# Two transformer layers: differential, gated linear and memory attention, convolutional gated FFN

A Trainium2 kernel in Tile, and a series of changes to it. Each change is traced through the code, then its result is given.

Activations and weights are split into a rounded float32r part `hi` and a remainder `lo`, and each projection product is three PE matmuls accumulated in a PSUM bank. Weight pieces arrive by DMA in `raw` tiles, are split by ACT and DVE into `whi`/`wlo` tiles with five slots each, and are taken in plan order by `weights`. PE runs in program order throughout, and `Filler` interleaves projection matmuls with the attention work. The FFN down projection combines seven block products per column half, with operand sums made by Pool in `make_sum` and `middle`, and ACT, DVE and Pool follow program order inside `down` and, with SP, in the `ini` block. Slot releases and tracked data dependences order most of the rest.

## The inputs

The reference program's inputs, by name, type and shape:

~~~text
x: float32 [1, 512, 1024]
mem: float32 [1, 256, 1024]
rel_bias: float32 [32, 6]
attn_norm: float32 [2, 1024]
ffn_norm: float32 [2, 1024]
mem_norm: float32 [2, 1024]
w_in_diff: float32 [1, 1024, 2560]
diff_qk_norm: float32 [1, 2, 64]
diff_lambda: float32 [1, 4, 64]
diff_out_norm: float32 [1, 128]
w_in_gla: float32 [1, 1024, 2576]
gla_gate_w: float32 [1, 16, 384]
gla_gate_b: float32 [1, 384]
gla_out_norm: float32 [1, 192]
w_mem_kv: float32 [2, 1024, 512]
mem_qk_norm: float32 [2, 2, 64]
w_out: float32 [2, 1024, 1024]
w_up: float32 [2, 1024, 5632]
conv_w: float32 [2, 3, 5632]
conv_b: float32 [2, 5632]
w_down: float32 [2, 2816, 1024]
~~~

## The kernel

This version passes the check below. Parts that the changes do not touch are left out, as marked.

~~~python
import math
from bisect import bisect
from collections import deque
from contextlib import ExitStack
from itertools import cycle
import concourse.bass as bass
import concourse.tile as tile
from concourse import mybir
from concourse._compat import with_exitstack
F32 = mybir.dt.float32
F32R = mybir.dt.float32r
I32 = mybir.dt.int32
AF = mybir.ActivationFunctionType
ALU = mybir.AluOpType
AX = mybir.AxisListType
PSUM = bass.MemoryType.PSUM
DRAM = bass.MemoryType.DRAM
D = 1024
S = 512
KT = D // 128
NB = S // 128
MEM = 256
DFF = 2816
NJ = 2 * DFF // 128
EPS = 1e-6
LAM_INIT = 0.8 - 0.6 * math.exp(-0.3 * 0)
WTILE = 1024
GROUPS = (3, 4, 4)
XS = 36
WB = 5
RAWS = 6
DOWN = ((0, "a11"), (0, "s1"), (0, "a12"), (0, "s2"), (0, "s4"), (0, "s3"), (1, "a11"), (0, "a22"),
        (1, "s1"), (1, "s2"), (1, "a12"), (1, "s3"), (1, "s4"), (1, "a22"))
STEPS, FILL = (8, 14, 20, 26), (3.2, 2.5, 1.2, 0.8, 1.3)
K8 = tuple(range(KT))
C4 = tuple(range(4))
PASS = ([[(c, (0, 1, 2)) for c in C4], [(c, (3, 6, 7, 4, 5)) for c in C4]],
        [[(c, (0, 1, 2, 6, 7)) for c in (0, 1, 2)] + [(3, (0, 1, 2))],
         [(c, (3, 4, 5)) for c in (0, 1, 2)] + [(3, (6, 7, 3, 4, 5))]])
def _ffn():
    steps, q = [], 0
    for i, nq in enumerate(GROUPS):
        steps += [("up", t) for t in range(2 * q + (i > 0), 2 * (q + nq) + (i + 1 < len(GROUPS)))]
        steps.append(("down", i))
        q += nq
    return steps
def _pieces():
    plan = []
    def piece(key, name, i, ks, *ranges):
        plan.append((key, name, i, ks, ranges))
    for l in range(2):
# ... lines 52 to 92 left out
    def __init__(self):
        self.q = deque()
        self.credit = 0.0
    def add(self, cost, fn):
        self.q.append((cost, fn))
    def mark(self, name):
        self.q.append((0.0, name))
    def _pop(self):
        cost, fn = self.q.popleft()
        if isinstance(fn, str):
            return fn
        fn()
        self.credit -= cost
        return None
    def fill(self, us):
        self.credit = min(self.credit, 0.0) + us
        while self.q and (self.credit > 0 or isinstance(self.q[0][1], str)):
            self._pop()
    def need(self, name):
        if any(fn == name for _, fn in self.q):
            credit = self.credit
            while self._pop() != name:
                pass
            self.credit = credit
    def flush(self):
        while self.q:
            self._pop()
        self.credit = 0.0
@with_exitstack
def trunk(ctx, tc, head_d, x_t, mem_t, wpack, cols_a_d, cols_d, conv_d, gate_d, rel_bias, diff_lambda, consts, onehot, out):
    nc = tc.nc
    mm = nc.tensor.matmul
    V, A, G = nc.vector, nc.scalar, nc.gpsimd
    perm = ctx.enter_context(tc.tile_pool(name="perm", bufs=1))
    xs = ctx.enter_context(tc.tile_pool(name="xs", bufs=1))
    wp = ctx.enter_context(tc.tile_pool(name="wp", bufs=2))
    cp = ctx.enter_context(tc.tile_pool(name="cp", bufs=4))
    ps = ctx.enter_context(tc.tile_pool(name="ps", bufs=2, space=PSUM))
    dr = ctx.enter_context(tc.tile_pool(name="dr", bufs=1, space=DRAM))
    ctx.enter_context(tc.manual_schedule(engines={mybir.EngineType.PE}))
    def bank(tag):
        return ps.tile([128, 512], F32, name=f"ps_{tag}", tag=tag)
    def xtile():
        return xs.tile([128, S], F32, name="xt", tag="xs", bufs=XS)
    def split_tiles(pool=None, tag="xs", bufs=XS):
        pool = pool or xs
        return (pool.tile([128, S], F32R, name=tag + "h", tag=tag, bufs=bufs),
                pool.tile([128, S], F32R, name=tag + "l", tag=tag, bufs=bufs))
    def small(name, bufs=None):
        return cp.tile([128, 16], F32, name=name, tag=name, bufs=bufs)
    def blk(b, w=128):
        return slice(w * b, w * b + w)
    C = perm.tile([128, 768], F32, name="C")
    ident, U, BEU = C[:, 0:128], C[:, 128:256], C[:, 256:384]
    MP, MF = C[:, 384:512].bitcast(I32), C[:, 512:640].bitcast(I32)
    ones = C[:, 640:768]
    eps = perm.tile([128, 1], F32, name="eps")
    V.memset(eps, EPS)
    def transpose(dst, src):
        n = src.shape[0]
        nc.tensor.transpose(dst, src, ident[:n, :n])
    def tables(name):
        tc.keep_in_program_order(A.preload_act_table_set(name))
    def newton(v, y, t):
        V.tensor_mul(t, y, y)
        V.scalar_tensor_tensor(t, t, -0.5, v, op0=ALU.mult, op1=ALU.mult)
        V.scalar_tensor_tensor(y, t, 1.5, y, op0=ALU.add, op1=ALU.mult)
    def rsqrt(src, n, inv, on_dve=False, y=None):
        v, t = small("rs_v")[:, :n], small("rs_t")[:, :n]
        y = small("rs_y")[:, :n] if y is None else y
# ... lines 163 to 174 left out
    at = [0]
    def split_weights(c, raw, hi, lo, pin=False):
        ins = A.copy(hi[:, c], raw[:, c])
        if pin:
            tc.keep_in_program_order(ins)
        V.tensor_sub(lo[:, c], raw[:, c], hi[:, c].bitcast(F32))
    def raw_tile():
        return wp.tile([128, WTILE], F32, name="raw", tag="raw", bufs=RAWS)
    def load_raw(raw, n):
        nc.sync.dma_start(raw[:, :n], wpack[at[0], :, :n])
        at[0] += 1
        return raw
    wsums = {}
    def make_sum(key, todo):
        n, name = 256 * GROUPS[key[2]], key[4]
        r = wsums.setdefault(key[:4], {})
        v = lambda t: r[t][:, :n]
        if name == "a11":
            for t in ("a11", "s3", "a22", "a12"):
                r[t] = load_raw(raw_tile(), n)
            r["s1"], r["s2"] = raw_tile(), raw_tile()
            G.tensor_add(v("s1"), v("s3"), v("a22"))
            G.tensor_sub(v("s2"), v("s1"), v("a11"))
            G.tensor_sub(v("s3"), v("a11"), v("s3"))
        if name == "s4":
            r["s4"] = r["a12"]
            G.tensor_sub(v("s4"), v("s4"), v("s2"))
        hi, lo = (wp.tile([128, WTILE], F32R, name=t, tag=t, bufs=WB) for t in ("whi", "wlo"))
        split_weights(slice(0, n), r[name], hi, lo)
        return hi, lo
    def make_piece(raws=None, between=None):
        key = plan[len(made)][0]
        if key[0] == "d":
            made.append(make_sum(key, blocks[len(made)]))
            return
        parts = []
        for i, (_, _, kk, _, w) in enumerate(blocks[len(made)]):
            n = len(kk)
            raw = load_raw(raw_tile(), n * w) if raws is None else raws[i]
            hi, lo = (wp.tile([128, WTILE], F32R, name=t, tag=t, bufs=WB) for t in ("whi", "wlo"))
            if between is not None and i == 3:
                between()
            split_weights(slice(0, n * w), raw, hi, lo, len(made) == 2)
            parts += [(hi[:, blk(j, w)], lo[:, blk(j, w)]) for j in range(n)]
        made.append(parts)
    used = [0]
    def prefetch(i):
        size = lambda j: 1 if plan[j][0][0] == "d" else len(blocks[j])
        by_block = plan[i][0][0] in "ud"
        while len(made) <= i or (len(made) < len(plan) and (
                sum(map(size, range(i, len(made) + 1))) <= WB if by_block else len(made) < i + 2)):
            make_piece()
    def weights(key, more=True):
        i = used[0]
        assert plan[i][0] == key, (plan[i][0], key)
        if more:
            prefetch(i)
        used[0] += 1
        parts, made[i] = made[i], None
        return parts
    def split(hi, lo, src, gain):
        A.activation(hi, src, AF.Copy, scale=gain)
        V.scalar_tensor_tensor(lo, src, gain, hi.bitcast(F32), op0=ALU.mult, op1=ALU.subtract)
    F = Filler()
    def gemm(sh, sl, nb, key, w, evac, hook=None):
        got, open_ = [], {}
        def unit(b, k0, k1):
            if not got:
                got.extend(weights(key))
            if k0 == 0:
                open_[b] = bank("mm")[:, :w]
            p = open_[b]
            for k in range(k0, k1):
# ... lines 248 to 250 left out
                mm(p, sl[k][:, blk(b)], hi, start=False, stop=k == KT - 1)
            if k1 == KT:
                if hook is not None and b == 0:
                    hook()
                evac(b, open_.pop(b))
        for b in range(nb):
            for k in range(0, KT, 2):
                F.add(6 * w / 2370.0, lambda b=b, k=k: unit(b, k, k + 2))
    def product(p, parts, n, pairs, ids=None):
        ids = range(len(parts)) if ids is None else ids
        first, last = (ids[0], ids[-1]) if len(ids) == len(parts) else (0, len(parts) - 1)
        for i in ids:
            (hi, lo), (bh, bl) = parts[i], pairs[i]
            mm(p, hi[:, blk(n)], bh, start=i == first, stop=False)
            mm(p, hi[:, blk(n)], bl, start=False, stop=False)
            mm(p, lo[:, blk(n)], bh, start=False, stop=i == last)
    xT = [None] * KT
    xh, xl = [None] * KT, [None] * KT
    xres = dr.tile([KT, 128, S], F32, name="xres")
    bias_d = dr.tile([6, 640], F32, name="bias_d")
    cols_a = perm.tile([128, 32], F32, name="cols_a")
    cols = perm.tile([128, 26], F32, name="cols")
    cv = [perm.tile([128, 4, NJ], F32, name=f"cv{l}") for l in range(2)]
    gw = perm.tile([96, 384], F32, name="gw")
    nlam = perm.tile([128, 1], F32, name="nlam")
    kmT = [perm.tile([128, 2, MEM], F32, name=f"kmT{l}") for l in range(2)]
    vm = [perm.tile([128, 2, MEM], F32, name=f"vm{l}") for l in range(2)]
    r_x = perm.tile([128, 3, 4], F32, name="r_x")
    r_mem = perm.tile([128, 2], F32, name="r_mem")
    def col(i, t=cols):
        return t[:, i:i + 1]
    c_attn = lambda l, k: col(8 * l + k, cols_a)
    c_mem = lambda l, k: col(16 + 8 * l + k, cols_a)
    c_ffn = lambda l, k: col(8 * l + k)
# ... lines 285 to 288 left out
    c_go = lambda t: col(23 + t)
    def group_norm(pool, y, nb, ng, d, on_dve=False):
        ss = small("ss")
        for b in range(0, nb, 2):
            sq = xtile()[:, :2 * ng * d]
            A.activation(sq, y[:, b:b + 2].rearrange("p b n -> p (b n)"), AF.Square)
            V.reduce_sum(ss[:, b * ng:(b + 2) * ng], sq.rearrange("p (g d) -> p g d", d=d), axis=AX.X)
        r = rsqrt(ss[:, :nb * ng], nb * ng, 1.0 / d, on_dve)
        yv = y.rearrange("p b (g d) -> p (b g) d", d=d)
        V.tensor_mul(yv, yv, r.unsqueeze(2).to_broadcast([128, nb * ng, d]))
    def bias_rows(rb, oh, bs):
        for c in (slice(0, 512), slice(512, 640)):
            n = c.stop - c.start
            p = bank("lg")
            mm(p[:6, :n], rb, oh[:, c], start=True, stop=True)
            V.tensor_copy(bs[c.start // 512], p[:6, :n])
    def lam(lv, lp):
        l2 = small("l2")[:, :2]
        lv4 = lv.rearrange("p (a c b) -> p a c b", a=2, c=2)
        V.tensor_mul(lp, lv4[:, :, 0], lv4[:, :, 1])
        V.reduce_sum(l2, lp, axis=AX.X)
        A.activation(l2, l2, AF.Exp)
        V.scalar_tensor_tensor(nlam, l2[:, 1:2], -LAM_INIT, l2[:, 0:1], op0=ALU.add, op1=ALU.subtract)
    tables("natural_log_exp_and_others")
    memT = [xtile() for _ in range(4)]
    first = [bank("mm"), bank("mm"), bank("sm"), bank("sm")]
    def squares(src, acc):
        sq = xtile()
        A.activation(sq, src, AF.Square)
        if acc[0] is not None:
            V.tensor_add(sq, sq, acc[0])
        acc[0] = sq
    def token_rsqrt(tag, sq, nb, y, on_dve=False):
        p = bank(tag)
        for b in range(nb):
            mm(p[:, b:b + 1], sq[:, blk(b)], ones[:, 0:1], start=True, stop=True)
        return rsqrt(p[:, :nb], nb, 1.0 / D, on_dve, y=y)
    def small_vectors():
        for c in (c_dq, c_mq(0), c_mq(1)):
            V.tensor_scalar_mul(c, c, 0.125)
        V.tensor_scalar_mul(c_do, c_do, 1.0 - LAM_INIT)
        for t in range(3):
            V.tensor_scalar_mul(c_go(t), c_go(t), 0.5)
        lam(lv, xtile()[:, 0:128].rearrange("p (a b) -> p a b", a=2))
    E = mybir.EngineType
    load = nc.sync.dma_start
    with tc.tile_pool(name="ini", bufs=1) as ip, tc.manual_schedule(engines={E.Activation, E.DVE, E.Pool, E.SP}):
        idle = ip.tile([128, 512], F32, name="idle")
        rb = ip.tile([32, 6], F32, name="rb")
        oh = ip.tile([32, 640], F32, name="oh")
        bs = xtile()[:6], xtile()[:6, :128]
        lv = xtile()[:, :256]
        G.memset(idle, 0.0)
        p = bank("tp")
        for n in (512, 320):
            mm(p[:, :n], idle[:, 0:128], idle[:, :n], start=True, stop=True)
        raws = [ip.tile([128, WTILE], F32, name=f"raw{i}") for i in range(4)]
        A.dma_start(raws[0][:, blk(0, S)], wpack[0, :, blk(0, S)])
        head = ip.tile([128, 32 + S], F32, name="head")
        for c in (slice(0, 32 + S // 2), slice(32 + S // 2, 32 + S)):
            load(head[:, c], head_d[:, c])
        xT[0] = head[:, 32:]
        for k in range(1, KT):
            xT[k] = xtile()
            load(xT[k], x_t[k])
            load(raws[k // 2][:, blk(k % 2, S)], wpack[k // 2, :, blk(k % 2, S)])
        load(cols_a, cols_a_d)
# ... lines 356 to 358 left out
        load(oh, onehot)
        second = [load_raw(raw_tile(), WTILE) for _ in range(3)]
        load(cols, cols_d)
        load(lv, diff_lambda[0].rearrange("a b -> (a b)").partition_broadcast(128))
        parts, acc, split_w = [], [None], [None]
        made.append(parts)
        def operands(k):
            if k % 2 == 0:
                split_w[0] = [wp.tile([128, WTILE], F32R, name=n, tag=n, bufs=WB) for n in ("whi", "wlo")]
# ... lines 368 to 409 left out
    def mem_squares():
        for i in range(4):
            squares(memT[i], mem_acc)
        sq = mem_acc[0]
        V.tensor_add(sq[:, 0:256], sq[:, 0:256], sq[:, 256:512])
    def mem_kv(l):
        hs, ls = [None] * KT, [None] * KT
        km = [None]
        def operands():
            if l == 0:
                mem_squares()
            km[0] = xtile().rearrange("p (b n) -> p b n", b=2)
            for k in range(KT):
                if k % 2 == 0:
                    mh, ml = split_tiles()
                c = blk(k % 2, 256)
                hs[k], ls[k] = mh[:, c], ml[:, c]
                split(hs[k], ls[k], memT[k // 2][:, c], c_mem(l, k))
        def ev(b, p):
            A.activation(km[0][:, b], p[:, :256], AF.Copy, scale=r_mem[:, b:b + 1])
            A.activation(vm[l][:, b], p[:, 256:], AF.Copy, scale=r_mem[:, b:b + 1])
        def keys():
            F.need(f"kv{l}")
            p = bank("lg")
            for hp in range(2):
                for b in range(2):
                    transpose(p[:, 256 * hp + 128 * b:256 * hp + 128 * b + 128], km[0][:, b, blk(hp)])
            A.activation(kmT[l].rearrange("p a b -> p (a b)"), p, AF.Copy, scale=c_mk(l))
        gemm(hs, ls, 2, ("kv", l), 512, ev,
             (lambda: token_rsqrt("lg", mem_acc[0], 2, r_mem)) if l == 0 else None)
        F.add(0.0, lambda: group_norm(None, km[0], 2, 4, 64))
        F.mark(f"kv{l}")
        return operands, keys
    class MemAttn:
        def __init__(self, pool, l, qm, mix, on_dve):
            self.pool, self.l, self.qm, self.mix, self.on_dve = pool, l, qm, mix, on_dve
            self.live = {}
        def norm(self):
            group_norm(self.pool, self.qm, NB, 4, 64, self.on_dve)
        def queries(self):
            self.qT = [xtile() for _ in range(2)]
            for hp in range(2):
                p = bank("tp")
                for b in range(NB):
                    transpose(p[:, blk(b)], self.qm[:, b, blk(hp)])
                A.activation(self.qT[hp], p, AF.Copy, scale=c_mq(self.l))
        def logits(self, b):
            sm, rc = small("smm")[:, :4], small("rcm")[:, :4]
            pl = bank("lg"), bank("lg")
            for hp in range(2):
                for j in range(2):
                    hh = blk(j, 64)
                    mm(pl[j][:, blk(hp, 256)], self.qT[hp][hh, blk(b)], kmT[self.l][hh, hp], start=True, stop=True)
            for j in range(2):
                nm = small("nmm")
                V.tensor_reduce(nm[:, :2], pl[j].rearrange("p (a b) -> p a b", a=2), axis=AX.X, op=ALU.max,
                                negate=True)
                pe = xtile()
# ... lines 468 to 474 left out
        def turn(self, u):
            pe = self.live[u]
            pt = bank("tp")
            for t in range(4):
                transpose(pt[:, blk(t)], pe[:, blk(t)])
            pT = xtile()
            (V.tensor_copy if self.l or u % 2 == 0 else A.copy)(pT, pt)
            self.live[u] = pT
# ... lines 483 to 496 left out
    def diff_layer(pool, mix, acc):
        r = r_x[:, 0]
        qm = pool.tile([128, NB, MEM], F32, name="qm", bufs=1)
        v0 = pool.tile([128, NB, 256], F32, name="v0", bufs=1)
        v12 = pool.tile([128, NB, 512], F32, name="v12", bufs=1)
        vs = [v0, v12[:, :, 0:256], v12[:, :, 256:512]]
        qk = {}
        def halves(d0, d1):
            def ev(b, p):
                A.activation(d0[:, b], p[:, :256], AF.Copy, scale=r[:, b:b + 1])
                A.activation(d1[:, b], p[:, 256:], AF.Copy, scale=r[:, b:b + 1])
            return ev
        def project_qk(pr):
            qk[pr] = (pool.tile([128, NB, 256], F32, name="qs", bufs=1),
                      pool.tile([128, NB, 256], F32, name="ks", bufs=1))
            gemm(xh, xl, NB, ("qk", pr), 512, halves(*qk[pr]))
            F.mark(f"qk{pr}")
        heads = {}
        def norms(pr, i):
            F.need(f"qk{pr}")
            group_norm(pool, qk[pr][i], NB, 4, 64)
        def prepare(h):
            pr, j = divmod(h, 2)
            t2 = []
            for src, g, nm in zip(qk[pr], (c_dq, c_dk), ("qT", "kT")):
                dst = pool.tile([128, S], F32, name=nm, bufs=3)
# ... lines 523 to 527 left out
            sm = cp.tile([128, 16], F32, name="smd", tag="smd")
# ... lines 529 to 531 left out
        def logits(u):
            h, i = divmod(u, 4)
            H = heads[h]
            nk = 128 * (i + 1)
            s2, nm, rc = H["s2"], H["nm"], H["rc"]
            if i == 0:
                bt = H["bt"] = pool.tile([128, S], F32, name="bt", bufs=2)
# ... lines 539 to 548 left out
            for m in range(2):
# ... lines 550 to 552 left out
                V.tensor_tensor_reduce(
                    out=em[:, :nk], in0=pl[:, :nk], in1=H["bt"][:, 127 + 128 * i::-1], scale=-1.0,
                    scalar=1e38, op0=ALU.add, op1=ALU.min, accum_out=n1)
                A.activation(em[:, :nk], em[:, :nk], AF.Exp, scale=-1.0, bias=n1,
                             accum_out=s2[:, m, i:i + 1])
                e.append(em)
            V.reciprocal(rc[:, 2 * i:2 * i + 1], s2[:, 1, i:i + 1])
            V.tensor_scalar(rc[:, 2 * i + 1:2 * i + 2], rc[:, 2 * i:2 * i + 1],
                            s2[:, 0, i:i + 1], nlam, op0=ALU.mult, op1=ALU.mult)
            V.scalar_tensor_tensor(e[1][:, :nk], e[1][:, :nk], rc[:, 2 * i + 1:2 * i + 2],
                                   e[0][:, :nk], op0=ALU.mult, op1=ALU.add)
            live[u] = e[1]
        def turn(u):
            i = u % 4
            nk = 128 * (i + 1)
            pt = bank("tp")
            for kb in range(i + 1):
                transpose(pt[:, blk(kb)], live[u][:, blk(kb)])
            wT = xtile()
            A.copy(wT[:, :nk], pt[:, :nk])
            live[u] = wT
        def values(u):
            h, i = divmod(u, 4)
            H = heads[h]
            if i == 0:
                F.need(f"v{h // 2}")
                H["po"] = bank("sm")
            po, wT = H["po"], live.pop(u)
            for kb in range(i + 1):
                mm(po[:, blk(i)], wT[:, blk(kb)], H["v"][:, kb, blk(H["j"])], start=kb == 0, stop=kb == i)
            if i == 3:
                rs, ss, sq = small("rs0")[:, :NB], small("ss")[:, :NB], xtile()
                V.reciprocal(rs, H["s2"][:, 0, :NB])
                for b in range(NB):
                    A.activation(sq[:, blk(b)], po[:, blk(b)], AF.Square, scale=rs[:, b:b + 1],
                                 accum_out=ss[:, b:b + 1])
                V.tensor_mul(rs, rs, rsqrt(ss, NB, 1.0 / 128))
                o = H["o"] = pool.tile([128, NB, 128], F32, name="o", bufs=2)
                V.tensor_mul(o, po.rearrange("p (b d) -> p b d", d=128),
                             rs.unsqueeze(2).to_broadcast([128, NB, 128]))
        def finish(h):
            p = bank("tp")
            for b in range(NB):
                transpose(p[:, blk(b)], heads[h]["o"][:, b])
            mh, ml = split_tiles()
            split(mh, ml, p, c_do)
            mix[h] = (mh, ml)
        qk[0] = (pool.tile([128, NB, 256], F32, name="qs", bufs=1),
                 pool.tile([128, NB, 256], F32, name="ks", bufs=1))
# ... lines 602 to 665 left out
    def gla_layer(pool, mix, acc):
        r = r_x[:, 2]
        qm = pool.tile([128, NB, MEM], F32, name="qm", bufs=1)
        q = pool.tile([128, NB, 384], F32, name="q", bufs=1)
        k = pool.tile([128, NB, 384], F32, name="k", bufs=1)
        v = pool.tile([128, NB, 768], F32, name="gv", bufs=1)
        rr = pool.tile([128, NB, 768], F32, name="rr", bufs=1)
        gl = pool.tile([128, NB, 16], F32, name="gl", bufs=1)
# ... lines 674 to 676 left out
        def scales():
            token_rsqrt("sm", acc[0], NB, r_x[:, 2], True)
            V.tensor_scalar_mul(rq[:, :NB], r, 96.0 ** -0.5)
            V.tensor_scalar_mul(rh[:, :NB], r, 0.5)
        def copy(dst, src, b, sc=r):
            A.activation(dst, src, AF.Copy, scale=sc[:, b:b + 1])
        def ev_gl(b, p):
            copy(gl[:, b], p[:, :16], b)
            copy(qm[:, b], p[:, 16:], b)
        def ev_r(b, p, off, w):
            th = xtile()[:, :w]
            d = rr[:, b, off:off + w]
            A.activation(th, p, AF.Tanh, scale=rh[:, b:b + 1])
            copy(d, p, b)
            V.scalar_tensor_tensor(d, th, 1.0, d, op0=ALU.add, op1=ALU.mult)
        def ev0(b, p):
            copy(q[:, b], p[:, :384], b, rq)
            copy(k[:, b, :128], p[:, 384:], b)
        def ev1(b, p):
            copy(k[:, b, 128:], p[:, :256], b)
            copy(v[:, b, :256], p[:, 256:], b)
# ... lines 698 to 726 left out
        for h in range(4):
# ... lines 728 to 734 left out
            sums.append(pool.tile([96, S], F32, name=f"gs{h}", bufs=1))
            V.tensor_tensor_scan(sums[h], keep, la, 0.0, op0=ALU.mult, op1=ALU.add)
            F.fill(1.5)
            if h == 1:
# ... lines 739 to 747 left out
            if t < 4:
                ma.logits(t)
            F.fill(4.0)
        egs = [xtile()[:96] for _ in range(2)]
        ie, ed, qi, ke, ki = (xtile()[:96] for _ in range(5))
        s = xtile()
        G.memset(s, 0.0)
        sv = s.rearrange("p (b n) -> p b n", b=NB)
        kd, o_, qx, e2 = {}, {}, {}, {}
        def decays(h):
            g, eg = sums[h], egs[h % 2]
            ends = small("hb")[:96, :8].rearrange("p (b c) -> p b c", b=NB)
            e2[h] = small("e2")[:96, :NB]
            g4 = g.rearrange("p (b c n) -> p b c n", b=NB, c=2)
            V.tensor_copy(ends[:, :, 1:2], g4[:, :, 1, 63:64])
            V.tensor_add(ends[:, :, 0:1], g4[:, :, 0, 63:64], g4[:, :, 1, 63:64])
            V.tensor_sub(ed.rearrange("p (c n) -> p c n", n=64),
                         ends.rearrange("p b c -> p (b c)").unsqueeze(2).to_broadcast([96, 8, 64]),
                         g.rearrange("p (c n) -> p c n", n=64))
            A.activation(eg, g, AF.Exp, scale=1.0 / 16)
# ... lines 768 to 770 left out
        def products(h):
# ... lines 772 to 778 left out
            x = qx[h] = pool.tile([96, NB, 192], F32, name="qx", bufs=2)
# ... lines 780 to 786 left out
        def scores(h):
            pp = bank("lg")
            for b in range(NB):
                mm(pp[:, blk(b)], ke[:, blk(b)], qi[:, blk(b)], start=True, stop=True)
            V.copy_predicated(sv, MF.unsqueeze(1).to_broadcast([128, NB, 128]),
                              pp.rearrange("p (b n) -> p b n", b=NB))
        def past_scores(h, b2):
            pp = bank("lg")
            for b in (2 * b2, 2 * b2 + 1):
                mm(pp[:, blk(b % 2, 192)], ki[:, blk(b)], qx[h][:, b], start=True, stop=True)
            pv = pp[:, :384].rearrange("p (b c n) -> p b c n", b=2, c=3)
            V.copy_predicated(
                sv[:, 2 * b2:2 * b2 + 2].rearrange("p b (c n) -> p b c n", c=2),
                MP.rearrange("p (c n) -> p c n", c=2).unsqueeze(1).to_broadcast([128, 2, 2, 64]), pv[:, :, 0:3:2])
            A.copy(sv[0:64, 2 * b2:2 * b2 + 2, 64:128], pv[0:64, :, 1])
        def turn_keys(h):
            pt = bank("tp")
            for b in range(3):
                transpose(pt[:, blk(b, 96)], ed[:, blk(b)])
            kd[h] = pool.tile([128, 3, 96], F32, name="kd", bufs=1)
            A.copy(kd[h].rearrange("p b d -> p (b d)"), pt[:, :288])
        state = {}
        def states(h, b2):
# ... lines 810 to 815 left out
            for b in bs:
                sl = p[:96, blk(b % 2, 192)]
                sn = pool.tile([96, 192], F32, name="st", bufs=4)
# ... lines 819 to 823 left out
        def outputs(h, b2):
            hv = blk(h, 192)
            if b2 == 0:
                o_[h] = pool.tile([128, NB, 192], F32, name="go", bufs=2)
            po = bank("sm")
            for b in (2 * b2, 2 * b2 + 1):
                oc = blk(b % 2, 192)
                mm(po[:, oc], s[:, blk(b)], v[:, b, hv], start=True, stop=b == 0)
                if b:
                    mm(po[:, oc], qx[h][:, b, 0:128], state[b - 1], start=False, stop=True)
            A.copy(o_[h][:, 2 * b2:2 * b2 + 2].rearrange("p b d -> p (b d)"), po[:, :384])
        def gate(pair):
            F.need(f"r{pair}")
            for h in (2 * pair, 2 * pair + 1):
                V.tensor_mul(rr[:, :, blk(h, 192)], rr[:, :, blk(h, 192)], o_[h])
        def finish(pair):
            for t in range(3 * pair, 3 * pair + 3):
                p = bank("tp")
                for b in range(NB):
                    transpose(p[:, blk(b)], rr[:, b, blk(t)])
                mh, ml = split_tiles()
                split(mh, ml, p, c_go(t % 3))
                mix[t] = (mh, ml)
                F.fill(1.2)
# ... lines 848 to 853 left out
        for h in range(4):
# ... lines 855 to 870 left out
            outputs(h, 1)
            group_norm(pool, o_[h], NB, 1, 192, True)
            F.fill(f)
            if h == 2:
# ... lines 875 to 880 left out
        F.flush()
    def load_x(src):
        for k in range(KT):
            xT[k] = xtile()
            nc.sync.dma_start(xT[k], src[k])
    def update(n, p, gain, acc):
        V.tensor_add(xT[n], xT[n], p)
        if gain is not None:
            settle(n, gain, acc)
    def settle(n, gain, acc):
        xh[n], xl[n] = split_tiles()
        split(xh[n], xl[n], xT[n], gain(n))
        squares(xT[n], acc)
    def out_proj(l, mix, part, acc, late=None):
        got, kk = {}, dict(PASS[l][part])
        turns = cycle(("mm", "mm", "sm", "sm") if late is not None else ("mm", "sm") if acc else ("mm",))
        def unit(n, i):
            c, ks = n // 2, kk[n // 2]
            if i == 0:
                if c not in got:
                    got[c] = weights(("o", l, part, c))
                got["p", n] = bank(next(turns))
            p = got["p", n]
            product(p, got[c], n % 2, [mix[k] for k in ks], (i,))
            if i == len(ks) - 1:
                update(n, p, None if acc is None else (lambda k: c_ffn(l, k)), acc)
        def give(units):
            for u in units:
                F.add(0.65, lambda u=u: unit(*u))
        units = [(2 * c + n, i) for c, ks in PASS[l][part] for n in range(2) for i in range(len(ks))]
        if late is None:
            return give(units)
        early = [u for u in units if u[0] < 4 and kk[u[0] // 2][u[1]] != late]
        give([u for u in early if u[0] < 3])
        return lambda: give([u for u in early if u[0] == 3] + [u for u in units if u not in early])
    def ffn(pool, l, acc):
        rB = pool.tile([128, S], F32, name="rB", bufs=1)
        us = pool.tile([128, 4 * (S + 32)], F32, name="us", bufs=1)
        us = [us[:, blk(i, S + 32)][:, :S + 2] for i in range(4)]
        for u in us:
            G.memset(u[:, 0:2], 0.0)
        nu = [0]
        def up(parts):
            i = nu[0]
            nu[0] += 1
            p = bank("mm" if i % 4 < 2 else "sm")
            product(p, parts, 0, list(zip(xh, xl)))
            return p, us[i % 4]
        def conv(p, u, j):
            V.tensor_mul(u[:, 2:], p, rB)
            c = pool.tile([128, S], F32, name="cvo", bufs=6)
            A.activation(c, u[:, 2:], AF.Identity, scale=cv[l][:, 2, j:j + 1], bias=cv[l][:, 3, j:j + 1])
            V.scalar_tensor_tensor(c, u[:, 1:S + 1], cv[l][:, 1, j:j + 1], c, op0=ALU.mult, op1=ALU.add)
            V.scalar_tensor_tensor(c, u[:, 0:S], cv[l][:, 0, j:j + 1], c, op0=ALU.mult, op1=ALU.add)
            return c
        def row_scales(sq):
            p = bank("tp")
            mm(p, ones, sq, start=True, stop=True)
            v, t = xtile(), xtile()
            A.activation(rB, p, AF.Ln, scale=1.0 / D, bias=eps)
            V.tensor_scalar(v, p, 1.0 / D, EPS, op0=ALU.mult, op1=ALU.add)
            A.activation(rB, rB, AF.Exp, scale=-0.5)
            newton(v, rB, t)
        def middle(n, m, op, prev):
            lo, hi = m[:, blk(0, 256)], m[:, blk(1, 256)]
            def put(dst, src):
                A.copy(dst[:, :, 0:256], src)
                V.tensor_sub(dst[:, :, 256:512], src, dst[:, :, 0:256].bitcast(F32))
            one = lambda t: t.rearrange("p (a b) -> p a b", a=1)
            if n == 0:
                t = pool.tile([128, 4, 256], F32, name="mt", bufs=1)
                b11, t1 = (xs.tile([128, S], F32R, name=x, tag="xs", bufs=XS) for x in ("b11", "t1"))
                G.tensor_sub(t[:, 0], hi, lo)
                put(one(b11), one(lo))
                put(one(t1), t[:, 0:1])
                op.update(b11=b11, t1=t1)
                return t, hi
            t, hi0 = prev
            G.tensor_sub(t[:, 1], hi, t[:, 0])
            G.tensor_sub(t[:, 2], hi, hi0)
            G.tensor_sub(t[:, 3], lo, t[:, 1])
            r = pool.tile([128, 5, S], F32R, name="mid", bufs=max(GROUPS))
            put(r[:, 0:2], m.rearrange("p (a b) -> p a b", a=2))
            put(r[:, 2:5], t[:, 1:4])
            op.update(zip(("b21", "b22", "t2", "t3", "t4"), (r[:, i] for i in range(5))))
        def down(g, mids, finish):
            last, ks = len(mids) - 1, tuple(range(len(mids)))
            parts, banks, first = {}, {}, used[0]
            def step(c, tag, w, m, ks=ks, start=False, more=True):
                if (c, w) not in parts:
                    parts[c, w] = weights(("d", l, g, c, w), more)
                elif more:
                    prefetch(first + more)
                if start:
                    banks[c, tag] = bank(tag)
                p = banks[c, tag]
                hi, lo = parts[c, w]
                for k in ks:
                    mv = mids[k][m]
                    for n in range(2):
                        o, ws = p[:, blk(n, 256)], slice(256 * k + 128 * n, 256 * k + 128 * n + 128)
                        terms = (hi, mv[:, 0:256]), (hi, mv[:, 256:512]), (lo, mv[:, 0:256])
                        for i, (a, b) in enumerate(terms):
                            mm(o, a[:, ws], b, start=start and (k, n, i) == (0, 0, 0), stop=k == last and i == 2,
                               skip_group_check=True)
            def add(c, tag, f, t):
                for n in range(2):
                    x = xT[4 * c + 2 * f + n][:, blk(t, 256)]
                    V.tensor_add(x, x, banks[c, tag][:, blk(n, 256)])
            def done(c, f):
                for n in range(2):
                    finish(4 * c + 2 * f + n)
            if g + 1 < len(GROUPS):
                step(0, "lg", "a11", "b11", start=True)
                add(0, "lg", 0, 0)
                step(0, "tp", "s1", "t1", start=True)
                add(0, "tp", 1, 1)
                step(0, "mm", "a12", "b21", start=True)
                add(0, "mm", 0, 0)
            else:
                step(0, "lg", "a11", "b11", ks[:-1], True)
                step(0, "tp", "s1", "t1", ks[:-1], True, False)
                step(0, "mm", "a12", "b21", ks[:-1], True, False)
                step(0, "lg", "a11", "b11", ks[-1:], more=False)
                add(0, "lg", 0, 0)
                step(0, "tp", "s1", "t1", ks[-1:], more=1)
                add(0, "tp", 1, 1)
                step(0, "mm", "a12", "b21", ks[-1:], more=2)
                add(0, "mm", 0, 0)
            step(0, "lg", "s2", "t2")
            add(0, "lg", 0, 1)
            step(0, "tp", "s4", "b22")
            add(0, "tp", 0, 1)
            done(0, 0)
            step(0, "lg", "s3", "t3")
            add(0, "lg", 1, 1)
            step(1, "lg", "a11", "b11", start=True)
            add(1, "lg", 0, 0)
            step(0, "lg", "a22", "t4")
            add(0, "lg", 1, 0)
            done(0, 1)
            step(1, "tp", "s1", "t1", start=True)
            add(1, "tp", 1, 1)
            step(1, "lg", "s2", "t2")
            add(1, "lg", 0, 1)
            step(1, "mm", "a12", "b21", start=True)
            add(1, "mm", 0, 0)
            step(1, "lg", "s3", "t3")
            add(1, "lg", 1, 1)
            step(1, "tp", "s4", "b22")
            add(1, "tp", 0, 1)
            done(1, 0)
            step(1, "lg", "a22", "t4")
            add(1, "lg", 1, 0)
            done(1, 1)
        acc2, mids, live = [None], [], []
        def finish(n):
            if l == 0:
                settle(n, lambda k: c_attn(1, k), acc2)
                nc.sync.dma_start(xres[n], xT[n])
            else:
                nc.sync.dma_start(out[n], xT[n])
        for what, i in _ffn():
            if what == "up":
                ua = up(weights(("u", l, i, 0)))
                if i == 0:
                    row_scales(acc[0])
                ug = up(weights(("u", l, i, 1)))
                ca = conv(*ua, i)
                cg = conv(*ug, 22 + i)
                A.activation(cg, cg, AF.Silu)
                V.tensor_mul(ca, ca, cg)
                if i % 2 == 0:
                    live = [{}, None]
                    mids.append(live[0])
                live[1] = middle(i % 2, ca, *live)
            else:
                n, last = GROUPS[i], i == len(GROUPS) - 1
                if last and l == 0:
                    tables("natural_log_exp_and_others")
                with tc.manual_schedule(engines={E.Activation, E.DVE, E.Pool}):
                    down(i, mids[:n], finish if last else lambda n: None)
                mids = mids[n:]
        return acc2
    acc = None
    for l in range(2):
        with tc.tile_pool(name=f"at{l}", bufs=2) as pool:
            mix = [None] * 8
            sums, acc = acc, [None]
            if l == 0:
                diff_layer(pool, mix, acc)
            else:
                gla_layer(pool, mix, sums)
                out_proj(1, mix, len(PASS[1]) - 1, acc)
                F.flush()
        with tc.tile_pool(name=f"ff{l}", bufs=2) as pool:
# ... lines 1077 to 1095 left out
def kernel(**inputs):
# ... lines 1097 to 1104 left out
    def wide(a, n):
        return a.reshape(n, 128).T
# ... lines 1107 to 1132 left out
    for name, a in layouts.items():
        a = np.ascontiguousarray(a)
        arrays[f"in_{name}_dram"] = a
        args.append(nc.dram_tensor(f"in_{name}_dram", a.shape, mybir.dt.from_np(a.dtype),
                                   kind="ExternalInput").ap())
    args.append(nc.dram_tensor("out_0_dram", (KT, 128, S), F32, kind="ExternalOutput").ap())
# ... lines 1139 to 1143 left out
~~~

## The check

Each version is built for the chip and then run in the instruction-level simulator with its race detector on. The run must end, and the outputs must be finite and agree with the reference within bounds. A version can fail by a data race (a PSUM bank conflict among them), a semaphore race, a deadlock, NaN or inf, wrong values, a read of memory that it has not written, or a refusal by the build. The simulator fills memory that was never written with NaN and refuses most reads of bytes that still belong to an earlier tile. Tile gives a tile its slot at its first write; tiles of one tag take their slots in the order in which the code first writes them, while other ready work may be reordered; a deadlock over slots is found when the kernel is built.

## Change 1, to the kernel above

~~~diff
--- before.py
+++ after.py
@@ -990,23 +990,15 @@
             def done(c, f):
                 for n in range(2):
                     finish(4 * c + 2 * f + n)
-            if g + 1 < len(GROUPS):
-                step(0, "lg", "a11", "b11", start=True)
-                add(0, "lg", 0, 0)
-                step(0, "tp", "s1", "t1", start=True)
-                add(0, "tp", 1, 1)
-                step(0, "mm", "a12", "b21", start=True)
-                add(0, "mm", 0, 0)
-            else:
-                step(0, "lg", "a11", "b11", ks[:-1], True)
-                step(0, "tp", "s1", "t1", ks[:-1], True, False)
-                step(0, "mm", "a12", "b21", ks[:-1], True, False)
-                step(0, "lg", "a11", "b11", ks[-1:], more=False)
-                add(0, "lg", 0, 0)
-                step(0, "tp", "s1", "t1", ks[-1:], more=1)
-                add(0, "tp", 1, 1)
-                step(0, "mm", "a12", "b21", ks[-1:], more=2)
-                add(0, "mm", 0, 0)
+            step(0, "lg", "a11", "b11", ks[:-1], True)
+            step(0, "tp", "s1", "t1", ks[:-1], True)
+            step(0, "mm", "a12", "b21", ks[:-1], True)
+            step(0, "lg", "a11", "b11", ks[-1:])
+            add(0, "lg", 0, 0)
+            step(0, "tp", "s1", "t1", ks[-1:])
+            add(0, "tp", 1, 1)
+            step(0, "mm", "a12", "b21", ks[-1:])
+            add(0, "mm", 0, 0)
             step(0, "lg", "s2", "t2")
             add(0, "lg", 0, 1)
             step(0, "tp", "s4", "b22")
~~~

The change drops the special case for the last group, so every group's `down` now runs `a11`, `s1` and `a12` over `ks[:-1]` first and `ks[-1:]` afterwards, with default prefetching. Two things are to be checked: whether every `whi`/`wlo` slot that a prefetched piece waits for is released by matmuls not waiting on that piece, and whether each bank is started once and complete before its `add`.

A `d` piece has size 1 against `WB = 5`. Counted from `first`, pieces 0 to 4 are made by the end of the `a11` call, and their tiles wait only for weights used before `down`. The `s1` call adds piece 5, which waits for `a11`'s slot, and the `a12` call adds piece 6, which waits for `s1`'s.

Those two slots return after the `ks[-1:]` matmuls. Ahead of these on PE stand only the `ks[:-1]` matmuls of pieces 0, 1 and 2, and their splits precede piece 5's on ACT and DVE. The repeated steps call `prefetch(first + 1)`; indices 1 to 7 already sum to seven, so nothing more is made. No slot waits on work behind it.

For column half 0, `start` is True once for each of `lg`, `tp` and `mm`, in the `ks[:-1]` call that contains `k = 0`. The Trainium skill's PSUM page states that this clears the whole bank's written bits, so columns 256 to 511 first overwrite, then accumulate. The `ks[-1:]` call supplies `k == last` with `start` False, and each bank's `add` follows it. The sums are complete and unchanged.

Verdict: it passes the check.

Result: the version passed the check.

## Change 2, on top of change 1

~~~diff
--- before.py
+++ after.py
@@ -218,17 +218,11 @@
             parts += [(hi[:, blk(j, w)], lo[:, blk(j, w)]) for j in range(n)]
         made.append(parts)
     used = [0]
-    def prefetch(i):
-        size = lambda j: 1 if plan[j][0][0] == "d" else len(blocks[j])
-        by_block = plan[i][0][0] in "ud"
-        while len(made) <= i or (len(made) < len(plan) and (
-                sum(map(size, range(i, len(made) + 1))) <= WB if by_block else len(made) < i + 2)):
-            make_piece()
-    def weights(key, more=True):
+    def weights(key):
         i = used[0]
         assert plan[i][0] == key, (plan[i][0], key)
-        if more:
-            prefetch(i)
+        while len(made) < min(i + (WB if key[0] in "ud" else 2), len(plan)):
+            make_piece()
         used[0] += 1
         parts, made[i] = made[i], None
         return parts
@@ -965,12 +959,10 @@
             op.update(zip(("b21", "b22", "t2", "t3", "t4"), (r[:, i] for i in range(5))))
         def down(g, mids, finish):
             last, ks = len(mids) - 1, tuple(range(len(mids)))
-            parts, banks, first = {}, {}, used[0]
-            def step(c, tag, w, m, ks=ks, start=False, more=True):
+            parts, banks = {}, {}
+            def step(c, tag, w, m, ks=ks, start=False):
                 if (c, w) not in parts:
-                    parts[c, w] = weights(("d", l, g, c, w), more)
-                elif more:
-                    prefetch(first + more)
+                    parts[c, w] = weights(("d", l, g, c, w))
                 if start:
                     banks[c, tag] = bank(tag)
                 p = banks[c, tag]
@@ -1050,7 +1042,7 @@
                 n, last = GROUPS[i], i == len(GROUPS) - 1
                 if last and l == 0:
                     tables("natural_log_exp_and_others")
-                with tc.manual_schedule(engines={E.Activation, E.DVE, E.Pool}):
+                with tc.manual_schedule(engines={E.Activation, E.DVE}):
                     down(i, mids[:n], finish if last else lambda n: None)
                 mids = mids[n:]
         return acc2
~~~

The change removes `prefetch`, lets `weights` make pieces up to `WB` ahead by piece count for "u" and "d" keys, and takes Pool out of `down`'s manual schedule. Two things are to be checked: whether pieces made ahead across a layer's end get `whi`/`wlo` slots without waiting on later work, and whether the Pool sums in `make_sum` keep a workable order over the `raw` slots.

Non-`d` pieces take one `whi` tile per block. Layer 1's projections cover `KT` = 8 row tiles: the 272 columns that `ev_gl` reads are 2176 columns, three tiles of `WTILE` = 1024, and the 512 of `ev0` are four. In layer 0's last `down`, the `(1, "a12")` call, index 10 of `DOWN`, now makes index 14, and the `(1, "s3")` call makes index 15.

The five slots then hold `s2`, `a12`, `s3`, `s4` and `a22`. The plan's own lines are left out; with the 272 columns as index 14 and the 512 as index 15, index 14's three tiles take the first three as their matmuls finish, and index 15's first tile takes `s4`'s. Its second tile needs `a22`'s; in the other order its first tile does. The `a22` matmuls accumulate into `lg`, so they wait for `add(1, "lg", 1, 1)`. On DVE, in program order, that add stands behind index 15's `V.tensor_sub`, which reads the `hi` that `A.copy` cannot write without the slot. The circle is closed.

Pool's sums are not at fault. Column half 1 needs all six `raw` slots, and the last returns with the split of `(0, "a22")`, which uses no Pool result. The later `raw` loads merely pile up behind the stuck splits.

Verdict: it deadlocks.

Result: the version deadlocked.

~~~text
DeadlockException: Deadlock detected!
Tile whi_5816 (needed by I-5818, InstTensorCopy from kernel.py::177) is waiting for a slot of tag 'whi' (without tag= or offset=, a tile's tag is its name) of pool 'wp' (bufs=5); all of that tag's slots are held by whi_5733, whi_5765, whi_5771, whi_5777, whi_5810.
Tile raw_5876 (needed by I-5877, InstDMACopy from kernel.py::184) is waiting for a slot of tag 'raw' (without tag= or offset=, a tile's tag is its name) of pool 'wp' (bufs=6); all of that tag's slots are held by raw_5814, raw_5820, raw_5826, raw_5858, raw_5864, raw_5870.
If the tiles on a line above must be live at the same time, raise bufs= for their tag or give some of them another tag.
  line 1123, in kernel: with _tile.TileContext(nc) as tc:
~~~

## Change 3, to the kernel above

~~~diff
--- before.py
+++ after.py
@@ -26,7 +26,7 @@
 LAM_INIT = 0.8 - 0.6 * math.exp(-0.3 * 0)
 WTILE = 1024
 GROUPS = (3, 4, 4)
-XS = 36
+X2, XS, EM = 16, 5, 7
 WB = 5
 RAWS = 6
 DOWN = ((0, "a11"), (0, "s1"), (0, "a12"), (0, "s2"), (0, "s4"), (0, "s3"), (1, "a11"), (0, "a22"),
@@ -134,8 +134,12 @@
         return ps.tile([128, 512], F32, name=f"ps_{tag}", tag=tag)
     def xtile():
         return xs.tile([128, S], F32, name="xt", tag="xs", bufs=XS)
-    def split_tiles(pool=None, tag="xs", bufs=XS):
-        pool = pool or xs
+    def pair(dt=F32):
+        t = xs.tile([128, 2, S], dt, name="x2", tag="x2", bufs=X2)
+        return t[:, 0], t[:, 1]
+    def split_tiles(pool=None, tag=None, bufs=None):
+        if pool is None:
+            return pair(F32R)
         return (pool.tile([128, S], F32R, name=tag + "h", tag=tag, bufs=bufs),
                 pool.tile([128, S], F32R, name=tag + "l", tag=tag, bufs=bufs))
     def small(name, bufs=None):
~~~

The change makes `split_tiles` by default return two halves of one tile under a new tag `x2` with sixteen slots, and cuts the `xs` tag from 36 slots to five. Two things are to be checked: whether five `xs` slots hold all `xtile` tiles live together, such as `memT` and `xT`, and whether sixteen `x2` slots hold the `xh`/`xl`, `mix` and `mem_kv` pairs live together.

`xtile()` still draws from tag `xs`, now with five slots. `memT`, `bs` and `lv` are created earlier but take no slot until written, and no line before the loop `for k in range(1, KT):` writes them. The loop's `load(xT[k], x_t[k])` is the tag's first write, seven times. `xT[1]` to `xT[5]` fill the five slots, and the load of `xT[6]` waits.

A slot returns only when its `xT` has been read, and every reader comes later in the code. The norm's sum of squares goes through `squares`, whose `sq = xtile()` must follow `xT[6]` and `xT[7]` in the tag's order. So `xT[1]` waits for work behind `xT[6]`, and `xT[6]` for `xT[1]`.

The sixteen `x2` slots are not what stops it: `xh`/`xl` need eight pairs and `mem_kv` four. A second shortage is in `gla_layer`, where `egs`, `ie` to `ki` and `s` are eight `xs` tiles used together; the loads come first.

Verdict: it deadlocks.

Result: the version deadlocked.

~~~text
DeadlockException: Deadlock detected!
Tile xt_138 (needed by I-139, InstDMACopy from kernel.py::357) is waiting for a slot of tag 'xs' of pool 'xs' (bufs=5); all of that tag's slots are held by xt_123, xt_126, xt_129, xt_132, xt_135.
If the tiles on a line above must be live at the same time, raise bufs= for their tag or give some of them another tag.
  line 1143, in kernel: with _tile.TileContext(nc) as tc:
~~~

## Change 4, on top of change 1

~~~diff
--- before.py
+++ after.py
@@ -218,17 +218,13 @@
             parts += [(hi[:, blk(j, w)], lo[:, blk(j, w)]) for j in range(n)]
         made.append(parts)
     used = [0]
-    def prefetch(i):
-        size = lambda j: 1 if plan[j][0][0] == "d" else len(blocks[j])
-        by_block = plan[i][0][0] in "ud"
-        while len(made) <= i or (len(made) < len(plan) and (
-                sum(map(size, range(i, len(made) + 1))) <= WB if by_block else len(made) < i + 2)):
-            make_piece()
-    def weights(key, more=True):
+    def weights(key):
         i = used[0]
         assert plan[i][0] == key, (plan[i][0], key)
-        if more:
-            prefetch(i)
+        size = lambda j: max(len(blocks[j]), 1) if plan[j][0][0] != "d" else 1
+        while len(made) <= i or (len(made) < len(plan) and (
+                sum(map(size, range(i, len(made) + 1))) <= WB if key[0] in "ud" else len(made) < i + 2)):
+            make_piece()
         used[0] += 1
         parts, made[i] = made[i], None
         return parts
@@ -965,12 +961,10 @@
             op.update(zip(("b21", "b22", "t2", "t3", "t4"), (r[:, i] for i in range(5))))
         def down(g, mids, finish):
             last, ks = len(mids) - 1, tuple(range(len(mids)))
-            parts, banks, first = {}, {}, used[0]
-            def step(c, tag, w, m, ks=ks, start=False, more=True):
+            parts, banks = {}, {}
+            def step(c, tag, w, m, ks=ks, start=False):
                 if (c, w) not in parts:
-                    parts[c, w] = weights(("d", l, g, c, w), more)
-                elif more:
-                    prefetch(first + more)
+                    parts[c, w] = weights(("d", l, g, c, w))
                 if start:
                     banks[c, tag] = bank(tag)
                 p = banks[c, tag]
~~~

The change folds `prefetch` into `weights`, keeps its lookahead by block count, and removes the `more` argument together with the prefetch that `step` issued on reused parts. Two things are to be checked: whether the new loop bounds the `whi`/`wlo` tiles made ahead as `prefetch` did, across changes of key kind too, and whether each piece is still made before the `step` that takes it.

The assertion `plan[i][0] == key` makes `key[0] in "ud"` the same test as `by_block`, and `size` still gives 1 for a `d` piece and the block count for any piece that has blocks. For "u" and "d" keys, the pieces from `i` on total at most five tiles, also where the next kind has several blocks. A new tile therefore waits only for pieces before `i`.

Their matmuls stand earlier on PE, except the second halves of `a11` and `s1`. Ahead of those PE needs only `a11`, `s1` and `a12`, already split. For other keys the loop stops at piece `i + 1`; its tiles wait for piece `i` or older, whose matmuls come first on PE, and ACT and DVE are free to reorder there.

`len(made) <= i` forces piece `i` to exist before it is returned. A repeated `step` finds its tiles in `parts`. The dropped call there was `prefetch(first + 1)`: after the `a12` call seven pieces were made, so its range of seven exceeded five and it made nothing. Every step gets its piece.

Verdict: it passes the check.

Result: the version passed the check.

## Change 5, to the kernel above

~~~diff
--- before.py
+++ after.py
@@ -928,7 +928,7 @@
             return p, us[i % 4]
         def conv(p, u, j):
             V.tensor_mul(u[:, 2:], p, rB)
-            c = pool.tile([128, S], F32, name="cvo", bufs=6)
+            c = pool.tile([128, S], F32, name="cvo", bufs=4)
             A.activation(c, u[:, 2:], AF.Identity, scale=cv[l][:, 2, j:j + 1], bias=cv[l][:, 3, j:j + 1])
             V.scalar_tensor_tensor(c, u[:, 1:S + 1], cv[l][:, 1, j:j + 1], c, op0=ALU.mult, op1=ALU.add)
             V.scalar_tensor_tensor(c, u[:, 0:S], cv[l][:, 0, j:j + 1], c, op0=ALU.mult, op1=ALU.add)
~~~

The change cuts the `cvo` tag, which holds the `conv` results `ca` and `cg`, from six slots to four. Two things are to be checked: whether four slots hold every `cvo` tile live at once, including the even step's `ca` that `middle` reads through `hi0` on the odd step, and whether each slot's release avoids waiting on a later `conv`, also where `down` falls between the two steps.

Each up step writes two `cvo` tiles, `ca` then `cg`. `cg` is last read by `V.tensor_mul(ca, ca, cg)`. An odd step's `ca` ends in its own `middle`; an even step's `ca` lasts until the odd step's `G.tensor_sub(t[:, 2], hi, hi0)`. The most that must live together is the even `ca`, the odd `ca` and the odd `cg`: three of four slots.

The odd `cg` is the tightest write. Both `ca` tiles of its pair wait for it, but the other two slots hold the even `cg` or tiles of an earlier pair. Their last readers, a product or an earlier `middle`, need only tiles already written, so a slot comes free. Even-step writes likewise wait only for such readers.

`down` falls after steps 6 and 14, with one even `ca` held. It writes no `cvo` tile and reads `mids[:n]`, whose pairs are complete. The four `mid` slots cover three pairs, then four and four, each reuse waiting on a `down` issued earlier. Step 7 or 15 then finds three other slots for its two tiles.

Verdict: it passes the check.

Result: the version passed the check.
